# A change to a kernel

A Trainium2 kernel in raw Bass. Each change is traced through the code before it is run; then its result is given, and at the end why.

## The inputs

From the reference program:

~~~python
D_MODEL = 2048
BATCH = 1
SEQ = 512
DEPTH = 1
CHUNK = 64
N_PREV_CHUNKS = 8
BAND = N_PREV_CHUNKS + 1
REL_CLIP = 128
A_HEADS = 8
A_HEAD_DIM = 128
A_WIDTH = A_HEADS * A_HEAD_DIM
LRU_WIDTH = 512
LRU_BLOCKS = 8
LRU_BLOCK_DIM = LRU_WIDTH // LRU_BLOCKS
CONV_WIDTH = 4
LRU_C = 8.0
N_MEM = 256
C_HEADS = 4
C_HEAD_DIM = 128
C_WIDTH = C_HEADS * C_HEAD_DIM
MIX_WIDTH = A_WIDTH + LRU_WIDTH + C_WIDTH
IN_WIDTH = 3 * A_WIDTH + 2 * LRU_WIDTH + C_WIDTH
N_BRANCHES = 3
PEER_HEADS = 8
N_KEYS = 128
N_EXPERTS = N_KEYS * N_KEYS
PEER_QDIM = 256
PEER_HALF = PEER_QDIM // 2
PEER_TOPK = 16
TOK_BLOCK = 128
EPS = 1e-6
NEG = -1e30
kernel_name = "hybrid_chunk_attn_rglru_memxattn_peer"
~~~

The reference program's inputs, by name, type and shape:

~~~text
x: float32 [1, 512, 2048]
mem: float32 [1, 256, 2048]
norm1_g: float32 [2048]
w_in: float32 [2048, 4608]
attn_q_norm_g: float32 [128]
attn_k_norm_g: float32 [128]
rel_bias: float32 [8, 257]
conv_w: float32 [4, 512]
conv_b: float32 [512]
lru_wa: float32 [8, 64, 64]
lru_ba: float32 [512]
lru_wx: float32 [8, 64, 64]
lru_bx: float32 [512]
lru_lambda: float32 [512]
mem_norm_g: float32 [2048]
w_mem_kv: float32 [2048, 1024]
xq_norm_g: float32 [128]
xk_norm_g: float32 [128]
w_gate: float32 [2048, 6144]
b_gate: float32 [6144]
w_branch: float32 [2048, 2048]
w_o: float32 [2048, 2048]
norm2_g: float32 [2048]
w_peer_q: float32 [2048, 2048]
peer_keys: float32 [8, 2, 128, 128]
peer_u: float32 [16384, 2048]
peer_v: float32 [16384, 2048]
~~~

## The kernel

This version passes the check below. Parts that the changes do not touch are left out, as marked.

~~~python
from contextlib import ExitStack
import concourse.bass as bass
import numpy as np
from concourse import mybir
F32 = mybir.dt.float32
U32 = mybir.dt.uint32
F32R = mybir.dt.float32r
ALU = mybir.AluOpType
ACT = mybir.ActivationFunctionType
AX_X = mybir.AxisListType.X
P = 128
D = 2048
KC = D // P
S = 512
# ... lines 15 to 19 left out
HC = 4
# ... lines 21 to 90 left out
    before, behind, n = [[] for _ in range(NH)], [[] for _ in range(NH)], 2
# ... lines 92 to 101 left out
def parts_split(n, half=1):
    return n + 1 if isinstance(n, int) and n < R_V else 2 * n - R_V + half + 1
class Steps:
    def __init__(self, eng, sem):
        self.eng, self.sem, self.start, self.n, self.turn, self.per = eng, sem, 0, 0, None, 0
# ... lines 107 to 115 left out
    def wait(self, n=None):
        n = self.start + (self.n if n is None else n)
        self.eng.wait_ge(self.sem, n if self.turn is None else self.turn * self.per + n)
def hybrid_block(nc, x_t, mem_t, g1, g2, gmem, head_g, w_memk, w_memv, w_qk, w_lru_in, w_v, rel_rev,
                 lru_w, lru_vec, w_mix, b_gate, w_o, w_pq, keys, w_exp, u_rows, v_rows, out_t):
    ctx = ExitStack()
    with ctx:
        def sb(name, shape, dt=F32):
            return ctx.enter_context(nc.sbuf_tensor(name, shape, dt))
        def sem(name):
            return ctx.enter_context(nc.semaphore(name))
        ones = sb("ones", [P, P])
# ... lines 128 to 140 left out
        QM, KV, QC, GL, XL = 0, 4096, 12288, 14336, 16384
        MK, MV, TZ, Z = 18448, 19472, 20496, 22544
        base = -(-nc.sbuf_base // 64) * 64
        def place(name, kib, dims, dt=F32):
            return nc.alloc_sbuf_tensor_at(name, [P, *dims], dt, offset=base + int(kib * 1024))
# ... lines 146 to 148 left out
        arena = place("arena", 96, [Z + 4096])
# ... lines 150 to 185 left out
        x_idx = place("x_idx", 200.25, [NX])
        x_both = place("x_both", 202.875, [NX, 2], U32)
        x_w = place("x_w", 200.3125, [NX])
        x_dot = place("x_dot", 200.375, [NX])
        x_act = place("x_act", 200.4375, [NX])
        x_more = place("x_more", 202.8125, [NX])
        x_sel = place("x_sel", 202.75, [NX])
        ident_r = place("ident_r", 203, [P], F32R)
        def at(offset, *dims):
            n = int(np.prod(dims))
            v = arena[:, offset:offset + n]
            if len(dims) == 1:
                return v
            names = "abcd"[:len(dims)]
            return v.rearrange(f"p ({' '.join(names)}) -> p {' '.join(names)}", **dict(zip(names[1:], dims[1:])))
        memT = at(QM, KC, MEM)
        xsq = at(KV, KC, S)
        msq = at(QC, KC, MEM)
        qT = at(QM, HA, S)
        kT = at(KV, HA, S)
        vA = at(KV + 4096, TT, HA * DH)
        qkc = at(QC, HC, S)
        gl = at(GL, LC, S)
        xl = at(XL, LC, S + TAPS - 1)
        mk = at(MK, HC, MEM)
        mv = at(MV, MT, HC * DH)
        rt = [at(Z + 1024 * i, S) for i in range(2)]
        sq = [at(Z + 1024 * i + 512, S) for i in range(2)]
        lw = at(TZ, 2, LC, P)
        xc = at(KV + 4096, LC, S)
        rg = at(KV + 6144, LC, S)
# ... lines 217 to 222 stand in the diff
        s_sb = [at(Z + s_at[TT] * e, s_at[TT]) for e in range(2)]
        pT = [at(Z + 2 * s_at[TT] + (0, 512, 896, 1152)[kt], (TT - kt) * P) for kt in range(TT)]
        pTc = [at(Z + 2 * s_at[TT] + 512 * kt, S) for kt in range(MT)]
        qs = [at(XL + 512 * e, S) for e in range(2)]
        vs = [at(XL + 1024 + 512 * e, TT, DH) for e in range(2)]
        merged = at(KV, KC, S)
        sig = at(Z, 3, S)
        branches = [qT[:, k, :] for k in range(HA)] + [gl[:, k, :] for k in range(LC)] + [qkc[:, k, :] for k in range(HC)]
        branch_hi = [mix_hi[k // 12][:, k % 12, :] for k in range(KC)]
        branch_lo = [mix_lo[w][:, k, :] for w, n in enumerate((HA, LC, HC)) for k in range(n)]
        rtx = at(Z + 2048, S)
        sumsq = at(Z, S)
        sqx = at(Z + 512, S)
        rt2 = at(Z + 1024, S)
        h2 = [at(Z + 1536 + 512 * i, S) for i in range(2)]
        kys = at(QC, 2 * PH, NKEYS)
        qp = at(GL, SLOTS, S)
        sc = at(XL, SLOTS, TT, NKEYS)
        sv = at(MK, 2, 2, TT, TOPK)
        si = at(MK + 256, 2, 2, TT, TOPK).bitcast(U32)
        fpos = at(MK + 512, TT, TOPK).bitcast(U32)
        fa = at(MK + 576, TT * TOPK).bitcast(U32)
        fb = at(MK + 640, TT * TOPK).bitcast(U32)
        fv = at(MK + 704, TT, TOPK)
        ires = at(MK + 768, TT, TOPK)
        jres = at(MK + 832, TT, TOPK)
        cand = at(Z, TT, TOPK, TOPK)
        pick = at(Z + 1024, 2, TT * TOPK, TOPK)
        route = at(TZ, 3, TT, PH, TOPK)
        gmx = at(MV, TT * PH)
        gsum = at(MV + 32, TT * PH)
        grec = at(MV + 64, TT * PH)
        routeT = at(XL, 3, TM)
        bank = [ctx.enter_context(nc.psum_tensor(f"bank{i}", [P, S], F32)) for i in range(8)]
# ... lines 257 to 273 left out
        h_made, h_high = sem("h_made"), sem("h_high")
# ... lines 275 to 280 left out
        head_sq, head_ss, head_rt, head_ok = sem("head_sq"), sem("head_ss"), sem("head_rt"), sem("head_ok")
# ... lines 282 to 296 left out
                self.exped = sem(f"{n}_exped")
                self.probs = sem(f"{n}_probs")
                self.turned = sem(f"{n}_turned")
                self.probsT = sem(f"{n}_probsT")
                self.mixed = sem(f"{n}_mixed")
                self.out = sem(f"{n}_out")
        at_a, at_c = Attention("band"), Attention("cross")
        qc_sq, qc_ss, qc_rt, qc_ok = sem("qc_sq"), sem("qc_ss"), sem("qc_rt"), sem("qc_ok")
        gl_gelu, gl_ok = sem("gl_gelu"), sem("gl_ok")
        gate_ok, y_used, merged_ok = sem("gate_ok"), sem("y_used"), sem("merged_ok")
        x2_ok, x2_sq, x2_sum = sem("x2_ok"), sem("x2_sq"), sem("x2_sum")
        h2_ready = sem("h2_ready")
        h2_made, h2_hi = sem("h2_made"), sem("h2_hi")
        raw_in = [sem(f"raw_in{i}") for i in range(2)]
        split_hi, split_lo = sem("split_hi"), sem("split_lo")
        third_hi, third_lo, last_sq = sem("third_hi"), sem("third_lo"), sem("last_sq")
        keys_in, pq_copied, pq_scores, sc_copied, sc_free = (
            sem("keys_in"), sem("pq_copied"), sem("pq_scores"), sem("sc_copied"), sem("sc_free"))
        g_shift, g_exp, route_ok, route_tr, route_copied = (
            sem("g_shift"), sem("g_exp"), sem("route_ok"), sem("route_tr"), sem("route_copied"))
        ident_ok, tok_mm, tok_copied = sem("ident_ok"), sem("tok_mm"), sem("tok_copied")
        acc_zero, gath_col, gath_free, gath_gelu, gath_act = (
            sem("acc_zero"), sem("gath_col"), sem("gath_free"), sem("gath_gelu"), sem("gath_act"))
        x_ready, x_put, x_mm, x_copied, x_spread = (
            sem("x_ready"), sem("x_put"), sem("x_mm"), sem("x_copied"), sem("x_spread"))
        gath_in = [sem(f"gath_in{i}") for i in range(4)]
        tail_tr, tail_added = sem("tail_tr"), sem("tail_added")
        oh_i, oh_a, oh_b = sem("oh_i"), sem("oh_a"), sem("oh_b")
        tab_mm, tab_copied = sem("tab_mm"), sem("tab_copied")
        tab_out = [sem(f"tab_out{i}") for i in range(2)]
        gel_out = [sem(f"gel_out{i}") for i in range(2)]
# ... lines 328 to 334 stand in the diff
        def cross_s(e, q):
            return s_sb[e][:, MEM * q:MEM * (q + 1)]
        def head_place(t, k):
            return arena[:, bass.ds((4 * t + k) * S + (t // 4) * (QC - 2 * HA * S), S)]
        def landed(eng, tile):
            eng.wait_ge(slot_in[tile % SLOTS], 16 * (tile // SLOTS + 1))
        block = ctx.enter_context(nc.Block())
        @block.sync
        def _(sync):
            def load(tile, src):
                if tile >= SLOTS:
                    sync.wait_ge(tile_done, tile - SLOTS + 1)
                slot = ring[tile % SLOTS][:, :, :].rearrange("p a b -> p (a b)")
                sync.dma_start(slot, src).then_inc(slot_in[tile % SLOTS], 16)
            def row(w, n):
                return w[bass.ds(n, 1)].rearrange("a p n -> p (a n)")
            for q in range(4):
                sync.dma_start(memT[:, 4 * q:4 * q + 4, :], mem_t[:, 4 * q:4 * q + 4, :]).then_inc(mem_in[q], 16)
            load(0, w_memk[0])
            for q in range(4):
                sync.dma_start(xT[:, 4 * q:4 * q + 4, :], x_t[:, 4 * q:4 * q + 4, :]).then_inc(x_in[q], 16)
            for k in range(1, HC):
                load(T_MK + k, w_memk[k])
            for k in range(4):
                load(T_MV + k, w_memv[k])
            def load_half(slot, src):
                sync.dma_start(ring[slot][:, :, :].rearrange("p a b -> p (a b)"), src).then_inc(pair_in[slot], 16)
            for k in range(2):
                sync.wait_ge(tile_done, T_MV + k + 1)
                load_half(k, w_lru_in[k])
            def load_pairs(w, split, first, turns):
# ... lines 366 to 388 left out
            def load_tile(n, src, slot, number=None):
                sync.wait_ge(split_lo, n - 1 if number is None else number)
# ... lines 391 to 503 left out
        def _(pool):
            nc.gpsimd.memset(ident[:, :], 0.0).then_inc(pool_step, 1)
            pool.iota(iota[:, :], [[1, P]], base=0, channel_multiplier=0,
                      allow_small_or_imprecise_dtypes=True).then_inc(const_made, 1)
            pool.wait_ge(pool_step, 1)
            pool.affine_select(out=ident[:, :], in_=ident[:, :], compare_op=ALU.not_equal, fill=1.0, base=0,
# ... lines 510 to 512 left out
            def low_part(slot, number):
                for q in range(4):
                    part = slice(4 * q, 4 * q + 4)
                    pool.wait_ge(quarter_hi, 4 * number + q + 1)
                    nc.gpsimd.tensor_tensor(p_lo[:, part, :], ring[slot][:, part, :], p_hi[:, part, :].bitcast(F32),
                                            ALU.subtract).then_inc(quarter_lo, 1)
# ... lines 519 to 534 left out
            def fill_low(i):
# ... lines 536 to 538 left out
                nc.gpsimd.tensor_tensor(p_lo[:, part, :], ring[number % 2][:, part, :], p_hi[:, part, :].bitcast(F32),
                                        ALU.subtract).then_inc(quarter_lo, 1)
# ... lines 541 to 579 left out
                pool.wait_ge(x2_sum, c + 1)
                xk = xT[:, bass.ds(c, 1), :].rearrange("p a s -> p (a s)")
                nc.gpsimd.tensor_tensor(sqx, xk, xk, ALU.mult).then_inc(x2_sq, 1)
                pool.wait_ge(x2_sq, c + 1)
                nc.gpsimd.tensor_tensor(sumsq, sumsq, sqx, ALU.add).then_inc(x2_sum, 1)
            with pool.Fori(0, KC // 2 - 1) as t:
                for k in range(2):
                    low_part(1 - k, 2 * t + S_WO + 1 + k)
                    add_square(2 * t + k)
            low_part(1, S_WO + KC - 1)
            add_square(KC - 2)
            def low(n, b):
                pool.wait_ge(split_hi, n + 1)
                nc.gpsimd.tensor_tensor(w_lo[b][:, :, :], ring[b][:, :, :], w_hi[b][:, :, :].bitcast(F32),
                                        ALU.subtract).then_inc(split_lo, 1)
            pool.wait_ge(split_lo, 3)
            low(3, 1)
            with pool.Fori(2, R_DVE // 2) as t:
                for b in range(2):
                    low(2 * t + b, b)
            low(R_DVE - 1, (R_DVE - 1) % 2)
            pool.wait_ge(x_ready, 2)
            for k in range(NS):
                part, of = slice(NX * k, NX * k + NX), slice(NX * k, NX * k + NX)
                pool.dma_start(x_idx[part, :], x_of[P - NX:, of]).then_inc(x_put, 16)
                pool.dma_start(x_w[part, :], x_wof[P - NX:, of]).then_inc(x_put, 16)
            def column(index, i, b):
                nc.gpsimd.tensor_copy(g_col[b][:, :], index[:, bass.ds(i, 1), :].rearrange("p a h -> p (a h)")).then_inc(gath_col, 1)
            def gather(first, rows, index, t, following=None):
                for b in range(4):
                    pool.wait_ge(gath_col, 4 * t + b + 1 + first)
# ... lines 611 to 617 stand in the diff
                        column(index, 4 * t + b + 2, (b + 2) % 4)
                    else:
                        column(following, b - 2, b - 2)
            def gather_all(first, rows, index, count, following, begin=0):
                with pool.Fori(begin, count // 4 - 1) as t:
                    gather(first, rows, index, t)
                gather(first, rows, index, count // 4 - 1, following)
            pool.wait_ge(x_copied, 4)
            pool.dma_start(x_dram, x_h[0:NX, :]).then_inc(x_spread, 16)
            pool.wait_ge(x_put, 32 * NS)
            pool.wait_ge(x_spread, 16)
            pool.wait_ge(tab_out[1], 16 * (NTB // 2))
            pool.wait_ge(x_ready, 5)
            pool.wait_ge(gath_free, 1)
            for b in range(2):
                column(g_both, b, b)
            gather(0, half_rows[0], g_both, 0)
            for k in range(NS):
                pool.dma_start(x_tok[NX * k:NX * k + NX, :, :], x_dram.rearrange("p (a n) -> p a n", a=KC)
                               ).then_inc(x_spread, 16)
            gather_all(0, half_rows[0], g_both, PAIRS, x_both, 1)
            gather_all(PAIRS, half_rows[0], x_both, NX, g_both)
            gather_all(ROWS_U, half_rows[1], g_both, PAIRS, x_both)
            gather_all(ROWS_U + PAIRS, half_rows[1], x_both, NX, x_both)
        @block.scalar
        def _(act_e):
            def f(out, in_, func=ACT.Copy, **kw):
                return nc.scalar.activation(out, in_, func, **kw)
            for dst, src in ((vecs[:, 0:KC], g1), (vecs[:, KC:2 * KC], g2), (vecs[:, 2 * KC:], gmem),
                             (hgain[:, :], head_g), (bgate[:, :], b_gate), (lvec[:, :, :], lru_vec)):
                act_e.dma_start(dst, src).then_inc(vec_in, 16)
# ... lines 649 to 663 left out
            def head_root(n, width, number):
                act_e.wait_ge(head_ss, number)
                f(rt[n % 2][:, 0:width], bank[4 + n % 2][:, 0:width], ACT.Sqrt, scale=1.0 / DH,
                  bias=eps[:, 0:1]).then_inc(head_rt, 1)
            for k in range(HC):
                act_e.wait_ge(tile_done, T_MK + k + 1)
                f(mk[:, k, :], bank[k][:, 0:MEM]).then_inc(acc_copied, 1)
                if k >= 2:
                    act_e.wait_ge(head_ss, k - 1)
                f(sq[k % 2][:, 0:MEM], bank[k][:, 0:MEM], ACT.Square).then_inc(head_sq, 1)
# ... lines 674 to 684 left out
            for c in range(KC):
                act_e.wait_ge(h_made, c + 1)
                f(norm_hi[:, c, :], hT[:, c, :]).then_inc(h_high, 1)
            def high_part(slot, number, tiles, used, quarters=range(4)):
                act_e.wait_ge(pair_in[slot], 16 * tiles)
                for q in quarters:
                    if q < 3:
                        act_e.wait_ge(part_used, 3 * number + q - 2)
                    else:
                        act_e.wait_ge(tile_done, used)
                    part = slice(4 * q, 4 * q + 4)
                    f(p_hi[:, part, :], ring[slot][:, part, :]).then_inc(quarter_hi, 1)
# ... lines 697 to 700 left out
            act_e.wait_ge(tile_done, T_MV + 4)
            for m in range(MT):
                f(mv[:, m, :], bank[2 + m][:, :]).then_inc(v_copied, 1)
            high_part(1, 1, 1, T_LRU + 1)
            act_e.wait_ge(vec_in, 16 * 6)
            act_e.wait_ge(lam_abs, 1)
            f(sp[:, 1, :], sp[:, 0, :], ACT.Exp, scale=-1.0).then_inc(lam_exp, 1)
            def two_ahead(n, quarters=range(4)):
                high_part(n % 2, n + 2 - T_LRU, (n - T_LRU) // 2 + 2, n + 2, quarters)
            act_e.wait_ge(xl_zero, 1)
            for k in range(LC):
                act_e.wait_ge(tile_done, T_LRU + k + 1)
                f(xl[:, k, TAPS - 1:], bank[k][:, :]).then_inc(lin_copied, 1)
                two_ahead(T_LRU + k)
            act_e.wait_ge(h_ready, KC)
            def gate_pair(p):
                side = p // 2
                for k in (2 * (p % 2), 2 * (p % 2) + 1):
                    act_e.wait_ge(lru_mm, LC * side + k + 1)
                    if side and k == 0:
                        act_e.wait_ge(conv_ok, LC)
                    f((rg, ig)[side][:, k, :], bank[6 + k % 2][:, :], ACT.Sigmoid, bias=lvec[:, 5 + side, k:k + 1]
                      ).then_inc(lru_sig, 1)
                if side == 0:
                    act_e.wait_ge(sp_ok, 1)
                    for k in (2 * p, 2 * p + 1):
                        act_e.wait_ge(lru_sig, k + 1)
                        f(rg[:, k, :], rg[:, k, :], ACT.Tanh, scale=sp[:, 5, k:k + 1]).then_inc(lru_tanh, 1)
            for t in range(N_QK // 4):
                for k in range(4):
                    act_e.wait_ge(tile_done, 4 * t + T_QK + k + 1)
# ... lines 732 to 739 stand in the diff
                        gate_pair(k)
# ... lines 741 to 747 stand in the diff
            for half in range(2):
                for n in range(3):
                    two_ahead(T_V + 4 * half + n)
                act_e.wait_ge(tile_done, T_V + 4 * half + 4)
                for m in range(TT):
                    f(vA[:, m, 512 * half:512 * half + 512], bank[4 * half + m][:, :]).then_inc(v_copied, 1)
                if half == 0:
                    two_ahead(T_V + 3)
            def exps(h):
                e = h % 2
                for i in range(TT):
                    if h < HA:
                        q = ORDER[i]
                        act_e.wait_ge(at_a.shifted, TT * h + i + 1)
                        f(band_s(e, q), band_s(e, q), ACT.Exp, bias=nmax[:, e, q:q + 1],
                          accum_out=ssum[:, e, q:q + 1]).then_inc(at_a.exped, 1)
                    else:
                        act_e.wait_ge(at_c.shifted, TT * (h - HA) + (i + 1 if i < 2 else TT))
                        f(cross_s(e, i), cross_ps[i], ACT.Exp, bias=nmax[:, e, i:i + 1], scale=SCALE,
                          accum_out=ssum[:, e, i:i + 1]).then_inc(at_c.exped, 1)
            def copies(h):
                if h <= HA:
                    act_e.wait_ge(at_a.mixed, h)
                else:
                    act_e.wait_ge(at_c.mixed, h - HA)
                if h < HA:
                    for kt in range(TT):
                        act_e.wait_ge(at_a.turned, TT * h + (TT if kt else 1))
                        f(pT[kt], t_ps[kt]).then_inc(at_a.probsT, 1)
                else:
                    for kt in range(MT):
                        act_e.wait_ge(at_c.turned, MT * (h - HA) + (MT if kt else 1))
                        f(pTc[kt], bank[4 + kt][:, :]).then_inc(at_c.probsT, 1)
            def fill_high(i):
                number, k = S_QC + 1 + i // 4, i // 4
                high_part(number % 2, number, number // 2 + 1, T_LRU + number, (i % 4,))
# ... lines 784 to 808 left out
            def next_tile(c, b, quarters=range(4)):
                high_part((b + 1) % 2, 4 * c + S_MIX + b + 1, 2 * c + (S_MIX + b + 1) // 2 + 1, 4 * c + T_MIX + b + 1,
                          quarters)
# ... lines 812 to 832 left out
            with act_e.Fori(0, KC // 2 - 1) as t:
                for k in range(2):
                    high_part(1 - k, 2 * t + S_WO + 1 + k, t + (S_WO + 1 + k) // 2 + 1, 2 * t + T_WO + k + 1)
            high_part(1, S_WO + KC - 1, (S_WO + KC) // 2, T_WO + KC - 1)
# ... lines 837 to 933 left out
            def halves_ahead(n, b, j=None):
# ... lines 935 to 938 left out
                if j is not None:
# ... lines 940 to 970 left out
        def _(dve):
# ... lines 972 to 976 left out
            v.memset(ones[:, :], 1.0).then_inc(const_made, 1)
# ... lines 978 to 1011 left out
            for c in range(KC + 1):
# ... lines 1013 to 1015 left out
                if c:
                    dve.wait_ge(h_high, c)
                    v.tensor_tensor(norm_lo[:, c - 1, :], hT[:, c - 1, :], norm_hi[:, c - 1, :].bitcast(F32),
                                    ALU.subtract).then_inc(h_ready, 1)
# ... lines 1020 to 1027 left out
                step(v.tensor_tensor(s4, s4, z2, ALU.mult))
                step(v.tensor_scalar(s4, s4, 1.0 / odd, None, ALU.add))
            step(v.tensor_tensor(s4, s4, z, ALU.mult))
            step(v.tensor_scalar(s4, s4, 8.0, None, ALU.mult))
            step(v.tensor_scalar(z, lam, -4.0, 0.0, ALU.mult, ALU.max))
            v.tensor_tensor(sp[:, 5, :], s4, z, ALU.add).then_inc(sp_ok, 1)
            for k in range(LC):
                dve.wait_ge(lin_copied, k + 1)
                step(v.tensor_scalar(xc[:, k, :], xl[:, k, 0:S], lvec[:, 0, k:k + 1], lvec[:, 4, k:k + 1],
                                     ALU.mult, ALU.add))
                for tap in range(1, TAPS):
                    ins = v.scalar_tensor_tensor(out=xc[:, k, :], in0=xl[:, k, tap:tap + S], scalar=lvec[:, tap, k:k + 1],
                                                 in1=xc[:, k, :], op0=ALU.mult, op1=ALU.add)
                    if tap < TAPS - 1:
                        step(ins)
                    else:
                        ins.then_inc(conv_ok, 1)
            def lru_factors(k):
                t, decay = rg[:, k, :], la[:, k, :]
                dve.wait_ge(lru_tanh, k + 1)
                step(v.tensor_scalar(lr, t, 1.0, None, ALU.add))
                step(v.reciprocal(lr, lr))
                step(v.tensor_scalar(decay, t, -1.0, 1.0, ALU.mult, ALU.add))
                step(v.tensor_tensor(decay, decay, lr, ALU.mult))
                step(v.scalar_tensor_tensor(out=t, in0=t, scalar=4.0, in1=lr, op0=ALU.mult, op1=ALU.mult))
                step(v.tensor_tensor(t, t, lr, ALU.mult))
                v.tensor_scalar(t, t, 1e-12, 1.0, ALU.max, ALU.min).then_inc(lru_m2, 1)
            def lru_scan(k):
                u = ig[:, k, :]
                dve.wait_ge(lru_sig, LC + k + 1)
                step(v.tensor_tensor(u, u, xc[:, k, :], ALU.mult))
                dve.wait_ge(lru_mult, k + 1)
# ... lines 1060 to 1068 stand in the diff
                    if t == 2:
                        lru_scan(k)
            dve.wait_ge(bias_in, 16)
            v.memset(tb[0:CHUNK, :, 2 * P - CHUNK:], NEG).then_inc(bias_ok, 1)
            dve.wait_ge(bias_ok, 1)
            def shift(e, q, row, scale, done):
                step(v.reduce_max(smax[:, e, q:q + 1], row, AX_X))
                v.tensor_scalar(nmax[:, e, q:q + 1], smax[:, e, q:q + 1], scale, None, ALU.mult).then_inc(done, 1)
            def take(h):
                e = h % 2
                if h >= HA:
                    for q in range(TT):
                        dve.wait_ge(at_c.scores, TT * (h - HA) + (q + 1 if q < 2 else TT))
                        shift(e, q, cross_ps[q], -SCALE, at_c.shifted)
                    return
                if h >= 2:
                    dve.wait_ge(at_a.turned, TT * (h - 1))
                for i, q in enumerate(ORDER):
                    dve.wait_ge(at_a.scores, TT * h + max(i + 1, 2))
                    near = max(q - 1, 0) * P
                    w = (q + 1) * P
                    row = band_s(e, q)
                    if near:
                        st.did(v.tensor_scalar(row[:, 0:near], band_ps[q][:, 0:near], SCALE, tb[:, h, 0:1], ALU.mult, ALU.add))
                    v.scalar_tensor_tensor(out=row[:, near:w], in0=band_ps[q][:, near:w], scalar=SCALE,
                                           in1=tb[:, h, 2 * P - (w - near):], op0=ALU.mult, op1=ALU.add
                                           ).then_inc(at_a.taken, 1)
                    if near:
                        st.wait()
                    dve.wait_ge(at_a.taken, TT * h + i + 1)
                    shift(e, q, row, -1.0, at_a.shifted)
            def scale(h):
# ... lines 1101 to 1136 left out
            for k in range(KC):
# ... lines 1138 to 1141 left out
                v.tensor_tensor(branch_lo[k], branches[k], branch_hi[k].bitcast(F32), ALU.subtract).then_inc(branch_ready, 1)
# ... lines 1143 to 1152 left out
            def merged_low(c):
                dve.wait_ge(m_hi_ok, c + 1)
                v.tensor_tensor(h_lo[:, c, :], merged[:, c, :], h_hi[:, c, :].bitcast(F32), ALU.subtract
# ... lines 1156 to 1172 left out
            for k in range(4):
                if k == 3:
                    dve.wait_ge(split_hi, 1)
                    v.tensor_tensor(w_lo[1][:, :, :], ring[0][:, :, :], w_hi[1][:, :, :].bitcast(F32), ALU.subtract
                                    ).then_inc(split_lo, 1)
                add_x(KC // 4 - 1, k)
            dve.wait_ge(x2_ok, KC)
            v.tensor_tensor(h2[0], xT[:, KC - 1, :], xT[:, KC - 1, :], ALU.mult).then_inc(last_sq, 1)
            dve.wait_ge(split_hi, 2)
            v.tensor_tensor(w_lo[0][:, :, :], ring[1][:, :, :], w_hi[0][:, :, :].bitcast(F32), ALU.subtract
                            ).then_inc(split_lo, 1)
            dve.wait_ge(norm_rt, 3)
            step(v.reciprocal(rt2, rt2))
            for c in range(KC + 1):
                if c < KC:
                    if c >= 2:
                        dve.wait_ge(h2_ready, c - 1)
                    v.scalar_tensor_tensor(out=h2[c % 2], in0=xT[:, c, :], scalar=vecs[:, KC + c:KC + c + 1],
                                           in1=rt2, op0=ALU.mult, op1=ALU.mult).then_inc(h2_made, 1)
                if c:
                    dve.wait_ge(h2_hi, c)
                    v.tensor_tensor(h_lo[:, c - 1, :], h2[(c - 1) % 2], h_hi[:, c - 1, :].bitcast(F32), ALU.subtract
                                    ).then_inc(h2_ready, 1)
            dve.wait_ge(const_made, 4)
            for q in range(4):
                part = slice(4 * q, 4 * q + 4)
                if q < 3:
                    dve.wait_ge(third_hi, q + 1)
                else:
                    dve.wait_ge(split_hi, 3)
                v.tensor_tensor(w_lo[0][:, part, :], ring[0][:, part, :], w_hi[0][:, part, :].bitcast(F32), ALU.subtract
                                ).then_inc(third_lo if q < 3 else split_lo, 1)
            v.tensor_copy(ident_r[:, :], ident[:, :]).then_inc(ident_ok, 1)
            dve.sem_inc(sc_free, 4)
# ... lines 1207 to 1214 stand in the diff
                    pause()
                    for s, val, idx in groups:
                        st.did(v.max_index(idx[:, half], val[:, half], s))
                    pause()
                    if half.start == 0:
                        for s, val, idx in groups:
                            st.did(v.match_replace(s, val[:, half], s, LOWEST))
                        pause()
            with dve.Fori(0, PH // 2) as t:
                st.loop(t, 2 * (15 * TT + 10))
                for e in range(2):
                    for side in range(2):
                        k = 2 * e + side
                        dve.wait_ge(sc_copied, 4 * t + k + 1)
                        best16([(sc[:, k, m, :], sv[:, e, side, m, :], si[:, e, side, m, :]) for m in range(TT)])
                        dve.sem_inc(sc_free, 1)
                    step(v.tensor_tensor(cand, sv[:, e, 0, :, :].unsqueeze(3).to_broadcast([P, TT, TOPK, TOPK]),
                                         sv[:, e, 1, :, :].unsqueeze(2).to_broadcast([P, TT, TOPK, TOPK]), ALU.add))
                    best16([(cand[:, m, :, :].rearrange("p a b -> p (a b)"), fv[:, m, :], fpos[:, m, :]) for m in range(TT)])
                    st.did(v.tensor_tensor(route[:, 2, :, bass.ds(2 * t + e, 1), :].rearrange("p m a k -> p m (a k)"),
                                           fv, fv, ALU.max))
                    pos = fpos.rearrange("p a b -> p (a b)")
                    st.did(v.tensor_scalar(fa, pos, 4, None, ALU.logical_shift_right))
                    step(v.tensor_scalar(fb, pos, TOPK - 1, None, ALU.bitwise_and))
                    for side, which in ((0, fa), (1, fb)):
                        st.did(v.tensor_tensor(pick[:, side, :, :], which.unsqueeze(2).to_broadcast([P, TT * TOPK, TOPK]),
                                               iota[:, 0:TOPK].unsqueeze(1).to_broadcast([P, TT * TOPK, TOPK]), ALU.is_equal))
                    st.wait()
                    for side in range(2):
                        pk = pick[:, side, :, :].rearrange("p (m k) n -> p m k n", m=TT)
                        st.did(v.tensor_tensor(pk, pk, si[:, e, side, :, :].unsqueeze(2).to_broadcast([P, TT, TOPK, TOPK]), ALU.mult))
# ... lines 1246 to 1253 left out
            v.tensor_tensor(gv, gv, gmx.unsqueeze(2).to_broadcast([P, TT * PH, TOPK]), ALU.subtract).then_inc(g_shift, 1)
# ... lines 1255 to 1269 left out
            dve.sem_inc(x_ready, 1)
# ... lines 1271 to 1274 left out
            def low(b, number):
                dve.wait_ge(split_hi, number)
                v.tensor_tensor(w_lo[b][:, :, :], ring[b][:, :, :], w_hi[b][:, :, :].bitcast(F32), ALU.subtract
# ... lines 1278 to 1307 left out
            dve.sem_inc(y_added, KC)
            dve.sem_inc(gath_free, 4)
            def low_half(b, n, half):
                part = slice(half * (KC // 2), (half + 1) * (KC // 2))
                dve.wait_ge(split_hi, parts_split(n, half))
                v.tensor_tensor(w_lo[b][:, part, :], ring[b][:, part, :], w_hi[b][:, part, :].bitcast(F32), ALU.subtract
                                ).then_inc(split_lo, 1)
            def weigh(g, a, j):
# ... lines 1316 to 1323 left out
                v.tensor_tensor(act_lo[a][:, j, 0:ND], raw, act_hi[a][:, j, 0:ND].bitcast(F32), ALU.subtract).then_inc(act_ok, 1)
# ... lines 1325 to 1465 left out
        def _(pe):
            def mm(out, lhsT, rhs, start=True, stop=True):
                return nc.tensor.matmul(out, lhsT, rhs, start=start, stop=stop)
            def project(n, out, rhs):
                landed(pe, n)
                for k in range(KC):
                    ins = mm(out, ring[n % SLOTS][:, k, :], rhs(k), start=(k == 0), stop=(k == KC - 1))
                ins.then_inc(tile_done, 1)
            def head_sum(n, width, number):
                pe.wait_ge(head_sq, number)
                mm(bank[4 + n % 2][:, 0:width], ones[:, :], sq[n % 2][:, 0:width]).then_inc(head_ss, 1)
            pe.wait_ge(const_made, 4)
            pe.wait_ge(mem_acc, 3)
            for c in range(4):
                ins = mm(bank[6][:, 0:MEM], ones[:, :], msq[:, c, :], start=(c == 0), stop=(c == 3))
            ins.then_inc(norm_ss, 1)
            landed(pe, T_MK)
            for c in range(KC):
                pe.wait_ge(mem_h, c + 1)
                ins = mm(bank[0][:, 0:MEM], ring[0][:, c, :], memT[:, c, :], start=(c == 0), stop=(c == KC - 1))
            ins.then_inc(tile_done, 1)
            for k in range(HC):
                if k:
                    project(T_MK + k, bank[k][:, 0:MEM], lambda c: memT[:, c, :])
                if k:
                    if k >= 3:
                        pe.wait_ge(head_rt, k - 2)
                    head_sum(k - 1, MEM, k)
                if k == 1:
                    pe.wait_ge(x_acc, 3)
                    pe.wait_ge(norm_rt, 1)
                    for c in range(4):
                        ins = mm(bank[6][:, :], ones[:, :], xsq[:, c, :], start=(c == 0), stop=(c == 3))
                    ins.then_inc(norm_ss, 1)
            pe.wait_ge(head_rt, HC - 2)
            head_sum(HC - 1, MEM, HC)
            pe.wait_ge(acc_copied, HC)
            pe.wait_ge(head_sq, HC)
            for n in range(4):
                landed(pe, T_MV + n)
                w = ring[n][:, :, :].rearrange("p (c a) b -> p c (a b)", c=4)
                for c in range(4):
                    for m in range(MT):
                        ins = mm(bank[2 + m][:, :], memT[:, 4 * n + c, m * P:(m + 1) * P], w[:, c, :],
                                 start=(n == 0 and c == 0), stop=(n == 3 and c == 3))
                ins.then_inc(tile_done, 1)
            def split_mm(out, wh, wl, rh, rl, start, stop):
                mm(out, wh, rh, start=start, stop=False)
                mm(out, wh, rl, start=False, stop=False)
                return mm(out, wl, rh, start=False, stop=stop)
            def project_split(number, out, r_hi, r_lo, between=None):
                for q in range(4):
                    pe.wait_ge(quarter_lo, 4 * number + q + 1)
# ... lines 1519 to 1525 stand in the diff
            def lru_gates(p):
                side = p // 2
                pe.wait_ge(lw_in, 64)
                for k in (2 * (p % 2), 2 * (p % 2) + 1):
                    pe.wait_ge(conv_ok, k + 1)
                    if p:
                        pe.wait_ge(lru_sig, 2 * p + k % 2 - 1)
                    mm(bank[6 + k % 2][:, :], lw[:, side, k, :], xc[:, k, :]).then_inc(lru_mm, 1)
            for k in range(LC):
                if k == 2:
                    pe.wait_ge(v_copied, MT)
# ... lines 1537 to 1543 stand in the diff
                    lru_gates(4 * t + k - 1)
            for t in range(2):
                for k in range(4):
                    if t == 0:
                        pe.wait_ge(lin_copied, k + 1)
                    else:
                        pe.wait_ge(head_sq, HC + k + 1)
                    project_split(4 * t + S_QK + k, bank[k][:, :], norm_hi, norm_lo,
                                  (lambda: with_gates(t, k)) if 4 * t + k <= 4 else lambda: last_head(t, k))
            with pe.Fori(2, N_QK // 4) as t:
                for k in range(4):
                    pe.wait_ge(head_sq, 4 * t + HC + k - 3)
                    project_split(4 * t + S_QK + k, bank[k][:, :], norm_hi, norm_lo, lambda: last_head(t, k))
            for half in range(2):
                if half:
                    pe.wait_ge(head_rt, HC + N_QK)
                for n in range(4):
                    wh, wl = (w[:, :, :].rearrange("p (c a) b -> p c (a b)", c=4) for w in (p_hi, p_lo))
                    for c in range(4):
                        pe.wait_ge(quarter_lo, 4 * (S_V + 4 * half + n) + c + 1)
                        for m in range(TT):
                            if half == 0 and n == 0 and c == 0:
                                pe.wait_ge(head_sq, HC + N_QK - TT + m + 1)
                            tok = slice(m * P, (m + 1) * P)
# ... lines 1568 to 1574 stand in the diff
                    pe.wait_ge(at_a.staged_q, h + 1)
                    pe.wait_ge(at_a.taken, TT * h)
                    for q in ORDER:
                        mm(band_ps[q], qs[h % 2][:, q * P:(q + 1) * P], kT[:, h, 0:(q + 1) * P]).then_inc(at_a.scores, 1)
                else:
                    j = h - HA
                    pe.wait_ge(at_c.staged_q, j + 1)
                    pe.wait_ge(at_a.taken, TT * HA)
                    pe.wait_ge(at_c.exped, TT * j)
                    for q in range(TT):
                        mm(cross_ps[q], qs[h % 2][:, q * P:(q + 1) * P], mk[:, j, :]).then_inc(at_c.scores, 1)
            def turn(h):
                e = h % 2
                if h <= HA:
                    pe.wait_ge(at_a.probsT, TT * h)
                    pe.wait_ge(at_a.out, h)
                else:
                    pe.wait_ge(at_c.probsT, MT * (h - HA))
                    pe.wait_ge(at_c.out, h - HA)
                for i in range(TT):
                    if h < HA:
                        q = ORDER[i]
                        pe.wait_ge(at_a.probs, TT * h + i + 1)
                        for kt in range(q + 1):
                            ins = nc.tensor.transpose(t_ps[kt][:, (q - kt) * P:(q - kt + 1) * P],
                                                      band_s(e, q)[:, kt * P:(kt + 1) * P], ident[:, :])
                            if i == TT - 1:
                                ins.then_inc(at_a.turned, 1)
                    else:
                        pe.wait_ge(at_c.probs, TT * (h - HA) + i + 1)
                        for kt in range(MT):
                            ins = nc.tensor.transpose(bank[4 + kt][:, i * P:(i + 1) * P],
# ... lines 1607 to 1609 left out
            def mix_head(h):
                e = h % 2
                if h < HA:
                    pe.wait_ge(at_a.staged_v, h + 1)
                    for kt in range(TT):
                        pe.wait_ge(at_a.probsT, TT * h + kt + 1)
                        ins = mm(bank[4][:, kt * P:], vs[e][:, kt, :], pT[kt], start=(kt == 0), stop=(kt == TT - 1))
                    ins.then_inc(at_a.mixed, 1)
                else:
                    j = h - HA
                    pe.wait_ge(at_c.staged_v, j + 1)
                    for kt in range(MT):
                        pe.wait_ge(at_c.probsT, MT * j + kt + 1)
                        ins = mm(bank[4][:, :], vs[e][:, kt, :], pTc[kt], start=(kt == 0), stop=(kt == MT - 1))
                    ins.then_inc(at_c.mixed, 1)
            def fill(i):
# ... lines 1626 to 1635 left out
                if q == 1 and 1 <= k <= HC:
                    pe.wait_ge(qc_sq, k)
                    mm(fill_ps[(k - 1) % 2], ones[:, :], fill_sq[(k - 1) % 2][:, :]).then_inc(qc_ss, 1)
# ... lines 1639 to 1683 left out
            mm(bank[6][:, :], ones[:, :], sumsq, start=True, stop=False)
            pe.wait_ge(last_sq, 1)
            mm(bank[6][:, :], ones[:, :], h2[0], start=False, stop=True).then_inc(norm_ss, 1)
            pe.wait_ge(keys_in, 16)
            def scores(n, k):
                pe.wait_ge(pq_copied, n + 1)
                for m in range(TT):
                    ins = mm(bank[4 + k][:, m * P:(m + 1) * P], qp[:, k, m * P:(m + 1) * P],
# ... lines 1692 to 1708 left out
            def u_tile(e, n, b, out, first=False, between=None):
# ... lines 1710 to 1712 left out
                for part in range(4):
                    ins = u_quarter(b, out, part)
                    if part == 1 and between is not None:
                        between()
# ... lines 1717 to 1749 left out
            for j in range(JG):
                n = R_U1 + j
                u_tile(n - E_R, n, n % 2, bank[BANK_U[n % 2]][:, 0:ND])
                if j == TOK_AFTER:
                    pe.wait_ge(ident_ok, 1)
                    pe.wait_ge(sc_copied, 2 * PH)
                    for c in range(KC):
                        dst = bank[4 + c // 4][:, (c % 4) * P:(c % 4 + 1) * P]
                        mm(dst, h_hi[:, c, TM:], ident_r[:, :], start=True, stop=False)
                        ins = mm(dst, h_lo[:, c, TM:], ident_r[:, :], start=False, stop=True)
# ... lines 1760 to 1769 left out
            def tables(t, b, first, parts=4):
                n = 2 * t + b + R_TAB
                for q in range(4):
# ... lines 1773 to 1776 left out
                    for half in range(2 if q < parts else 0):
                        if not (first and b == 0 and q < 2):
                            pe.wait_ge(tab_copied, 2 * k + half - 3)
                        for i in range(4):
                            at_row = 4 * half + i
                            ins = mm(bank[4 + 2 * (q % 2) + half][:, i * P:(i + 1) * P], ohA[q % 2][:, at_row, :],
# ... lines 1783 to 1796 left out
            def x_tokens():
                pe.wait_ge(tab_copied, TAB_PARTS)
                for c in range(KC):
                    dst = bank[4 + c // 4][0:NX, (c % 4) * P:(c % 4 + 1) * P]
                    mm(dst, h_hi[:, c, ND:TM], ident_r[:, :], start=True, stop=False)
                    ins = mm(dst, h_lo[:, c, ND:TM], ident_r[:, :], start=False, stop=True)
# ... lines 1803 to 1840 left out
            for c in range(KC):
                ins = mm(bank[4][:, NX * c:NX * c + NX], x_acc2[:, c, :], x_sel[:, :])
# ... lines 1843 to 1893 left out
~~~

## The check

Each version is built for the chip and then run in the instruction-level simulator with its race detector on. The run must end, and the outputs must be finite and agree with the reference within bounds. A version can fail by a data race, a semaphore race, a deadlock, NaN or inf, wrong values, a read of memory that it has not written, or a refusal by the build. The simulator fills memory that was never written with NaN and refuses most reads of bytes that still belong to an earlier tile.

## Change 1, to the kernel above

~~~diff
--- before.py
+++ after.py
@@ -217,6 +217,10 @@
         ig = at(XL, LC, S)
         la = at(Z + 2048, LC, S)
         lr = at(TZ + 1536, S)
+        sq_hi = [place(f"sq_hi{i}", 199.0625 + 2 * i, [S], F32R) for i in range(2)]
+        sq_lo = [nc.alloc_sbuf_tensor_at(f"sq_lo{i}", [P, S], F32R, offset=base + 96 * 1024 + 4 * (Z + 1024 * i + 512))
+                 for i in range(2)]
+        ones_r = place("ones_r", 203.0625, [P], F32R)
         fill_sq = [place(f"fill_sq{i}", 199.0625 + 2 * i, [S]) for i in range(2)]
         tb = at(TZ, HA, 2 * P)
         s_at = [P * q * (q + 1) // 2 for q in range(TT + 1)]
@@ -328,7 +332,7 @@
         wg_in, act_raw = [sem(f"wg_in{i}") for i in range(2)], [sem(f"act_raw{i}") for i in range(2)]
         u_gelu, act_part, act_ok, y_added = sem("u_gelu"), sem("act_part"), sem("act_ok"), sem("y_added")
         out_done = sem("out_done")
-        wait_held, pool_held = sem("wait_held"), sem("pool_held")
+        held, head_lo = sem("held"), sem("head_lo")
         dve_step, pool_step = sem("dve_step"), sem("pool_step")
         def band_s(e, q):
             return s_sb[e][:, s_at[q]:s_at[q + 1]]
@@ -611,7 +615,7 @@
                     for half in range(2):
                         to = 2 * (b % 2) + half
                         pool.wait_ge(gath_free, 8 * t + 2 * b + half + 1 + 2 * first)
-                        pool.sem_inc(pool_held, 1)
+                        pool.sem_inc(held, 1)
                         pool.indirect_dma_start(grow[to][:, :], None, rows,
                                                 bass.IndirectOffsetOnAxis(g_col[b][:, half:half + 1], 0)).then_inc(gath_in[to], 16)
                     if following is None or b < 2:
@@ -732,8 +736,10 @@
                     f(head_place(t, k), bank[k][:, :]).then_inc(acc_copied, 1)
                     act_e.wait_ge(head_ss, 4 * t + k + HC - 1)
                     f(sq[k % 2], bank[k][:, :], ACT.Square).then_inc(head_sq, 1)
+                    act_e.wait_ge(head_sq, 4 * t + k + HC + 1)
+                    f(sq_hi[k % 2][:, :], sq[k % 2]).then_inc(h_high, 1)
                     ahead = (k % 2, 4 * t + S_QK + k + 2, 2 * t + S_QK // 2 + k // 2 + 2, 4 * t + T_QK + k + 2)
-                    high_part(*ahead, quarters=(0,))
+                    high_part(*ahead, quarters=(0, 1, 2))
                     act_e.wait_ge(head_ok, 4 * t + k + HC - 1)
                     head_root(k, S, 4 * t + k + HC + 1)
                     if t == 0:
@@ -741,7 +747,7 @@
                     if t == 2:
                         act_e.wait_ge(lru_m2, k + 1)
                         f(rg[:, k, :], rg[:, k, :], ACT.Sqrt).then_inc(lru_mult, 1)
-                    high_part(*ahead, quarters=(1, 2, 3))
+                    high_part(*ahead, quarters=(3,))
             act_e.wait_ge(lru_ok, LC)
             act_e.wait_ge(rel_out, 16)
             act_e.dma_start(tb, bass.AP(rel_dram, P - 1, [[HA * EXT - 1, P], [EXT, HA], [1, 2 * P]])).then_inc(bias_in, 16)
@@ -1060,9 +1066,13 @@
                 step(v.tensor_tensor(u, u, rg[:, k, :], ALU.mult))
                 v.tensor_tensor_scan(out=gl[:, k, :], data0=la[:, k, :], data1=u, initial=0.0, op0=ALU.mult, op1=ALU.add
                                      ).then_inc(lru_ok, 1)
+            v.tensor_copy(ones_r[:, :], ones[:, :]).then_inc(head_lo, 1)
             dve.wait_ge(conv_ok, LC)
             for t in range(N_QK // 4):
                 for k in range(4):
+                    dve.wait_ge(h_high, KC + 4 * t + k + 1)
+                    v.tensor_tensor(sq_lo[k % 2][:, :], sq[k % 2], sq_hi[k % 2][:, :].bitcast(F32), ALU.subtract
+                                    ).then_inc(head_lo, 1)
                     head_norm(k, head_place(t, k), S, hgain[:, t // 2:t // 2 + 1], 4 * t + k + HC + 1)
                     if t == 1:
                         lru_factors(k)
@@ -1207,8 +1217,8 @@
             def best16(groups):
                 def pause():
                     st.wait()
-                    dve.sem_inc(wait_held, 1)
-                dve.sem_inc(wait_held, 1)
+                    dve.sem_inc(held, 1)
+                dve.sem_inc(held, 1)
                 for half in (slice(0, 8), slice(8, 16)):
                     for s, val, idx in groups:
                         st.did(v.max(val[:, half], s))
@@ -1519,7 +1529,7 @@
                     for c in range(4 * q, 4 * q + 4):
                         ins = split_mm(out, p_hi[:, c, :], p_lo[:, c, :], r_hi[:, c, :], r_lo[:, c, :], c == 0, c == KC - 1)
                     ins.then_inc(part_used if q < 3 else tile_done, 1)
-                    if q == 0 and between is not None:
+                    if q == 2 and between is not None:
                         between()
             pe.wait_ge(h_ready, KC)
             pe.wait_ge(head_rt, HC)
@@ -1537,7 +1547,10 @@
                 project_split(k, bank[k][:, :], norm_hi, norm_lo)
             def last_head(t, k):
                 pe.wait_ge(head_rt, 4 * t + k + HC - 2)
-                head_sum((k - 1) % 4, S, 4 * t + k + HC)
+                n = (k - 1) % 2
+                pe.wait_ge(head_lo, 4 * t + k + 1)
+                mm(bank[4 + n][:, :], ones_r[:, :], sq_hi[n][:, :], start=True, stop=False)
+                mm(bank[4 + n][:, :], ones_r[:, :], sq_lo[n][:, :], start=False, stop=True).then_inc(head_ss, 1)
             def with_gates(t, k):
                 if t or k:
                     last_head(t, k)
@@ -1568,7 +1581,7 @@
                             ins = split_mm(bank[4 * half + m][:, :], norm_hi[:, 4 * n + c, tok], norm_lo[:, 4 * n + c, tok],
                                            wh[:, c, :], wl[:, c, :], n == 0 and c == 0, n == 3 and c == 3)
                         ins.then_inc(part_used if c < 3 else tile_done, 1)
-                        if half == 0 and n == 0 and c == 0:
+                        if half == 0 and n == 0 and c == 2:
                             last_head(N_QK // 4, 0)
             def head_scores(h):
                 if h < HA:
~~~

### Trace

1. Hunks in order.
 - H1 adds `sq_hi[i]` (F32R, 199.0625+2i KiB), `sq_lo[i]` (F32R at arena offset Z+1024i+512), and `ones_r` (203.0625 KiB).
 - H2 replaces `wait_held`, `pool_held` with `held`, `head_lo`.
 - H3 and H7 move the sem_incs onto `held`.
 - H4 adds a wait on `head_sq` and a ScalarE copy to `sq_hi` with `h_high`; `high_part` now takes quarters 0,1,2.
 - H5 leaves quarter 3 for later.
 - H6 adds VectorE's `ones_r` copy and the `sq_lo` subtraction, both on `head_lo`.
 - H8 runs `between` after q==2.
 - H9 makes `last_head` two F32R matmuls into bank 4+n.
 - H10 moves the final `last_head` to c==2.

2. Addresses. `sq[i]` is `at(Z+1024*i+512, S)` in an arena placed at 96 KiB. `sq_lo[i]` is at `base + 96*1024 + 4*(Z+1024*i+512)`, which is the same 2048 bytes under another name. So the subtraction works in place, with identical input and output addresses. `sq_hi` covers 199.0625–201.0625 and 201.0625–203.0625 KiB, exactly the bytes of `fill_sq`. `ones_r` covers 203.0625–203.5625 and meets `ident_r` (203–203.5). It extends 64 bytes beyond the printed end of `ident_r`. The total cannot be formed, since `nc.sbuf_base` and lines 150–185 are not visible.

3. Overlapping names in time. `ident_r` is written by VectorE in the last phase, long after the head sums. `x_idx`, `x_w`, `x_both` and the others are filled near the gathers. Before any later `fill_sq` write, ScalarE has passed `head_root` of tile 15, which waits `head_ss` >= 20. That is posted by the matmul that follows the last `sq_hi` read, and the Trainium skill's TensorE page says MATMULs complete in program order. The printed names therefore do not collide.

4. `ones_r` reads `ones`, which VectorE itself wrote at the start. Is that completion seen? The conv loop before it waits `lin_copied`, posted by ScalarE after `tile_done`, posted by TensorE after `pe.wait_ge(const_made, 4)`. The memset posts `const_made`, so the chain orders it.

5. Semaphore `h_high`. ScalarE posts 16 in the norm loop, then one per tile. With q heads and k heads, N_QK is 16. VectorE's wait for n=4t+k is 16+n+1: 17 for n=0, 23 for n=6, 32 for n=15. Only ScalarE posts it in the lines shown, in queue order, and the old waits stop at 16. No other post can satisfy them.

6. Semaphore `head_lo`. `ones_r` gives 1 and tile m gives m+2. `last_head(t,k)` treats m=4t+k-1 and waits 4t+k+1=m+2. For m=0 it is 2, m=6 is 8, and m=15 (`last_head(4,0)`) is 17. The slot is `(k-1)%2`: k=0 gives 1, matching odd m; k=1 gives 0. In the Fori only t is a register, and k stays a Python integer. The removed `head_sum` wait on `head_sq` is covered: Square, then the `head_sq` wait, then the hi copy, then `h_high`, then `head_lo`.

7. Reads after writes. ScalarE waits `head_sq` >= n+5 before reading `sq`, which is Square's own completion (4 memory heads plus n+1). VectorE waits `h_high`, which comes after both the Square and the copy. TensorE waits `head_lo`. Every operand is written under its F32R name by ScalarE or VectorE, and both matmul operands are F32R.

8. Reuse of slot n%2. Before Square n, `head_ss` >= n+3 = 4+(n-1) means tiles 0..n-2 are summed. For n=2 it is 5, so tile 0's second matmul is done and with it the reads of `sq_hi[0]` and `sq_lo[0]`. VectorE's own read of those slots precedes `head_lo`, hence precedes `head_ss`. For n=0 the wait is 3 and the memory head k=2 has used `sq[0]`; for n=1 it is 4 and head 3 has used `sq[1]`.

9. PSUM banks 4/5. `last_head` for m waits `head_rt` >= m+3, so root m-2 has read the bank. The pair uses start=True then start=False in one bank, with nothing else written there between them. The accumulation is hi plus lo of the same squares, so values keep nearly fp32 accuracy. Lru gates use banks 6/7.

10. Does the new order deadlock? ScalarE at tile n issues quarters 0,1,2 of tile n+2, each waiting `part_used` 3*number+q-2, which is quarter q of tile n+1. TensorE posts q=2's `part_used` on `ins` before `between()`. It can get there: quarters 0–2 of tile n+1 were issued at iteration n-1. Then `last_head` for tile n needs `head_rt` of n-2 (done) and `head_lo` of n, whose `h_high` precedes the quarters in ScalarE's queue. VectorE reaches iteration n after norm n-1, whose root ScalarE issued at iteration n-1. `head_root(n)` then proceeds. Had `between` stayed at q==0, nothing would change in this count; with q==2 all three waits are already met.

11. Quarter 3 of tile n+2 waits `tile_done` of tile n+1, after that same `between`. TensorE's q=3 of n+1 needs the quarter issued at the end of iteration n-1, which waited only for tile n. Order in `quarter_hi` remains 0,1,2,3, so `low_part` counts stay right.

12. First trips. The last LRU `two_ahead` prepares tile 1 and needs tile 0 done; tile 0 has no `last_head`. At tile 1, `between` runs `last_head` for m=0 then `lru_gates(0)`, needing `conv_ok` 1 and 2. ScalarE takes root 0, then `gate_pair(0)`, then quarter 3. At tile 4, gates(3) waits `lru_sig` 5 and 6, which gate_pair(2) supplies at iteration 2. VectorE's `lru_scan(k)` at n=8+k waits `lru_mult`, posted after root n and before quarter 3; it closes.

13. Last trip. At n=15, ScalarE's quarters for V tile 1 wait for c=0..2 of V tile 0. Those need `head_sq` up to 20, and Square 15 precedes them. `part_used` at c==2 comes before `last_head(4,0)`. Root 15 follows, then quarter 3. TensorE's half==1 wait `head_rt` >= 20 is met.

14. `held`. VectorE and Pool both add to it, but every use of both old names is renamed in the diff and none is a wait or clear. No wait can be met by the wrong increment, and the number of semaphores is unchanged.

15. Weighing. No printed line gives a race, a cycle or an unwritten read. The riskiest access is the in-place `sq_lo` over `sq`, closed by `dve.wait_ge(h_high, KC + 4 * t + k + 1)` ahead and `head_ss` before the next Square. What remains is a hidden placement sharing 199–203.56 KiB or the 64 bytes beyond `ident_r`. The forecast is a pass.

Verdict before the run: it passes the check (chance of passing: 85 in 100).

### Result

The version failed with a data race.

~~~text
RaceCondition: Single-core race (core 0)
WRITE(arena_55) without proper synchronization with prior op WRITE(sq_hi0_120) which is Activation instruction #160, but this WRITE is only synchronized with Activation instructions through #156.
Prior Instruction I-2475 : ACT Activation wait:S[head_sq]>=13 out=[dt.float32r@sq_hi0_120_set:[[512, 128], [1, 512]]] in=[dt.float32@arena_55_set+23056:[[26640, 128], [1, 512]], 0, 1, 0] func=ActivationFunctionType.Copy  update:S[h_high]++1
Current Instruction I-4796 : DVE TensorScalarPtr wait:S[dve_step]>=70 out=[dt.float32@arena_55_set+26128:[[26640, 128], [1, 512]]] in=[dt.float32@arena_55_set+11776:[[26640, 128], [1, 512]], -1, 1] op0=AluOpType.mult reverse0=False op1=AluOpType.add reverse1=False apply_transpose=False is_tensor_scalar_addr=False is_scalar_tensor_tensor=False is_tensor_tensor_scan=False negate_second_output=False  update:S[dve_step]++1
~~~

## Trying a fix

The message pairs ScalarE's copy into `sq_hi0` (instruction #160) with VectorE's write at arena element 26128, synchronized with ScalarE only through #156. `head_sq` >= 13 makes the copy n=8; 26128 is Z+2048+3*512, `decay` of `lru_factors(3)` at n=7. The arena has Z+4096 = 26640 floats, so from 96 KiB it ends at 200.0625 KiB. The added `sq_hi[0]` starts at 199.0625 and shares its last 256 floats, half of `la[:, 3, :]`. Step 2 compared it only with `fill_sq`, which lives later. ScalarE may run ahead into n=8, and `la` must survive until `lru_scan(3)` at n=11, so a wait cannot cure this; other bytes must. `qkc`'s fourth slice is likely idle between `msq` and the cross queries. `sq_hi[1]` and `ones_r` start beyond the arena and can stay.

~~~diff
--- before.py
+++ after.py
@@ -218,5 +218,5 @@
         la = at(Z + 2048, LC, S)
         lr = at(TZ + 1536, S)
-        sq_hi = [place(f"sq_hi{i}", 199.0625 + 2 * i, [S], F32R) for i in range(2)]
+        sq_hi = [place(f"sq_hi{i}", (96 + (QC + 3 * S) / 256, 201.0625)[i], [S], F32R) for i in range(2)]
         sq_lo = [nc.alloc_sbuf_tensor_at(f"sq_lo{i}", [P, S], F32R, offset=base + 96 * 1024 + 4 * (Z + 1024 * i + 512))
                  for i in range(2)]
~~~

`sq_hi[0]` moves to 150–152 KiB, arena floats 13824 to 14335, clear of `la`, `gl`, `xc` and `rg`. The `msq` sums precede the first copy, and `head_root` of tile 15 follows the last read before later phases begin. No semaphore count or space total changes. The risks are a left-out user of that slice during the query and key tiles, and a later fault that the early stop hid; both look small. Chance of passing: 84 in 100.

The patched version passed the check.

The run confirms that moving `sq_hi[0]` off the arena's tail cures the fault; the patched version was not run on a chip. No order is added, and no overlap or part of the change is given up. That `qkc`'s fourth slice is idle then rested partly on left-out lines; the pass supports it for the simulated run. `sq_hi[1]` and `ones_r` stayed put, and the check raised nothing there.

## Why change 1 failed

The message reports two writes to the same bytes by two engines with no semaphore order between them; the rule covers overlapping accesses by two engines of which at least one is a write. A chip is harmed on every schedule: VectorE waits for `h_high` 27, posted by the n=10 copy, before `lru_scan(3)` reads `la`. That copy also comes after the decay is written: Square n=10 waits `head_ss` 13, which needs `head_lo` 10, posted by VectorE after `lru_factors(3)`. So half of that decay is squares. Before the change, `fill_sq[0]` was the only printed placement outside the arena that shared that tail, and it likely serves the attention fills, after `act_e.wait_ge(lru_ok, LC)`.

The trace in hindsight. Step 2 noted that `sq_hi` covers "exactly the bytes of `fill_sq`" and never asked what else lives there. The same step used the arena's 96 KiB base for `sq_lo` but did not compute its end from `arena = place("arena", 96, [Z + 4096])`. Step 3 compared only `ident_r`, the `x_` buffers and the later `fill_sq` writes, and concluded that the "printed names therefore do not collide", which is false. An address safe for `fill_sq` during attention was taken as safe during the q/k tiles.

Step 12 reached `lru_scan` and closed it on `lru_mult` alone, without following its `la` operand. Step 15 said that no printed line gives a race, which is false. It put the remaining risk in "a hidden placement", though the overlapping one was printed, and called the `sq_lo` access riskiest; the patched version keeps that alias and passes. The semaphore counts in steps 5 to 9 recount correctly.

To carry over. When a new buffer takes the address of an existing one but is used in a different phase, compute the end of every neighbouring allocation in bytes and list every view live in that phase, including the last slice of a large arena.
